# A change to a kernel

A Trainium2 kernel in raw Bass. Each change is traced through the code before it is run; then its result is given, and at the end why.

## The inputs

From the reference program:

~~~python
D_MODEL = 1024
BATCH = 1
SEQ = 128
DEPTH = 1
DEC_BATCH = 1
DEC_SEQ = 1024
PAST_LEN = 128
GRID_W = 64
MLA_HEADS = 4
MLA_NOPE = 128
MLA_ROPE = 64
MLA_QK = MLA_NOPE + MLA_ROPE
MLA_V = 128
Q_RANK = 512
KV_RANK = 256
ROPE_AXIS = MLA_ROPE // 2
ROPE_BASE = 10000.0
Q_BLOCK = 128
RET_HEADS = 4
RET_DK = 128
RET_DV = 128
RET_CHUNK = 128
IN_SIZES = (Q_RANK, KV_RANK, MLA_ROPE, RET_HEADS * RET_DK, RET_HEADS * RET_DK, RET_HEADS * RET_DV, RET_HEADS * RET_DV)
IN_DIM = Q_RANK + KV_RANK + MLA_ROPE + 2 * RET_HEADS * RET_DK + 2 * RET_HEADS * RET_DV
MIX_DIM = MLA_HEADS * MLA_V + RET_HEADS * RET_DV
PEER_HEADS = 8
PEER_QDIM = 256
PEER_HALF = PEER_QDIM // 2
N_KEYS = 128
N_EXPERTS = N_KEYS * N_KEYS
PEER_TOPK = 16
PEER_BLOCK = 128
EPS = 1e-6
kernel_name = "hybrid_mla_retention_peer_diffusion_step"
~~~

The reference program's inputs, by name, type and shape:

~~~text
x_prompt: float32 [1, 128, 1024]
x_sample: float32 [1, 1024, 1024]
c: float32 [1, 1024]
cache_ckv: float32 [1, 1, 128, 256]
cache_krope: float32 [1, 1, 128, 64]
state_ret: float32 [1, 1, 2, 4, 128, 128]
c_ctx: float32 [1024]
w_ada: float32 [1, 1024, 6144]
b_ada: float32 [1, 6144]
norm1_w: float32 [1, 1024]
w_in: float32 [1, 1024, 2880]
q_norm_w: float32 [1, 512]
w_uq: float32 [1, 512, 768]
kv_norm_w: float32 [1, 256]
w_ukv: float32 [1, 256, 1024]
q_head_norm_w: float32 [1, 192]
k_head_norm_w: float32 [1, 192]
ret_decay_logit: float32 [1, 2, 4]
ret_gn_w: float32 [1, 512]
w_out: float32 [1, 1024, 1024]
norm2_w: float32 [1, 1024]
w_pq: float32 [1, 1024, 2048]
sub_keys1: float32 [1, 128, 128]
sub_keys2: float32 [1, 128, 128]
u_table: float32 [1, 16384, 1024]
v_table: float32 [1, 16384, 1024]
~~~

## The kernel

This version passes the check below. Parts that the changes do not touch are left out, as marked.

~~~python
import itertools
import numpy as np
import concourse.bass as bass
from concourse import mybir
from contextlib import ExitStack
F32 = mybir.dt.float32
F32R = mybir.dt.float32r
U16 = mybir.dt.uint16
U32 = mybir.dt.uint32
BF16 = mybir.dt.bfloat16
F16 = mybir.dt.float16
ALU = mybir.AluOpType
# ... lines 13 to 16 left out
KD = D // P
TILES = 9
# ... lines 19 to 85 left out
        self.eng, self.sem, self.base, self.n = eng, sem, 0, 0
# ... lines 87 to 118 left out
def stage_modulation(nc, sem, m, keep, a):
    CHUNKS, ORDER = 8, (1, 0, 4, 3)
    QUARTERS, RING, DEPTH = 4, 4, 8
    UNITS, KU = QUARTERS * CHUNKS, KD // QUARTERS
# ... lines 123 to 125 left out
    sc_both, sc_upper, sel = keep.sc_both, keep.sc_upper, keep.sel
# ... lines 127 to 138 left out
    prow = m.ps("prow", [P, 2, 512])
# ... lines 140 to 144 left out
        sem(x) for x in ("sig_done", "cond_full", "sc_ready", "ada_hi_full", "ada_lo_full", "unit_done", "rows_done", "post_done"))
    mod_done = sem("mod_done")
    dve_a, act_a, lg_ready, ln_in, ln_out, rel_done = (
        sem(x) for x in ("dve_a", "act_a", "lg_ready", "ln_in", "ln_out", "rel_done"))
    ss, rms, rec, xn_full, turned, modulated_full, hi_full, lo_full = (
        sem(x) for x in ("first_ss", "first_rms", "first_rec", "first_xn", "first_turned", "first_mod", "first_hi", "first_lo"))
# ... lines 151 to 156 left out
    with nc.Block() as block:
        @block.sync
        def _(sp):
            def load(u):
                wait_count(sp, ada_lo_full, u - DEPTH + 1)
                c, q = divmod(u, QUARTERS)
# ... lines 163 to 165 left out
            for u in range(QUARTERS):
# ... lines 167 to 174 left out
            for u in range(QUARTERS, DEPTH):
# ... lines 176 to 194 left out
        def _(pe):
            def unit(u):
                (c, q), s = divmod(u, QUARTERS), u % RING
# ... lines 198 to 200 left out
                for k in range(KU):
                    kk = q * KU + k
                    nc.tensor.matmul(prow[0:4, c % 2, :], sc_both[:, kk, :], wa_hi[s][:, k, :], start=kk == 0, stop=False)
                    last = nc.tensor.matmul(prow[0:4, c % 2, :], sc_upper[:, kk, :], wa_lo[s][:, k, :], start=False, stop=kk == KD - 1)
# ... lines 205 to 211 left out
            def turn(t):
# ... lines 213 to 218 left out
            for c in range(CHUNKS):
                for q in range(QUARTERS):
                    unit(QUARTERS * c + q)
# ... lines 222 to 225 left out
                if c == 3:
                    turn(0)
                if c == 6:
                    turn(1)
            post(CHUNKS - 1)
        @block.vector
        def _(dve):
# ... lines 233 to 237 left out
            nc.vector.tensor_copy(sc_both[:, :, 0:2], scT[:])
            nc.vector.tensor_copy(sc_upper[:, :, 0:2], scT[:])
            nc.vector.tensor_sub(sc_upper[:, :, 2:4], scT[:], scT[:]).then_inc(cond_full, 1)
            dve.wait_ge(cond_full, 2)
            nc.vector.tensor_sub(sc_both[:, :, 2:4], scT[:], sc_both[:, :, 0:2].bitcast(F32)).then_inc(sc_ready, 1)
# ... lines 243 to 260 left out
            def biased(c):
                dve.wait_ge(unit_done, QUARTERS * (c + 1))
                dve.wait_ge(bias_in, 16)
                wait_count(dve, post_done, c - 2)
                nc.vector.tensor_add(mrow[c % 3], prow[0:4, c % 2, :], bias[:, at(c):at(c) + 512]).then_inc(rows_done, 1)
# ... lines 266 to 283 left out
                nc.vector.tensor_sub(keep.h_first[1][t][:], hT[:], keep.h_first[0][t][:].bitcast(F32)).then_inc(lo_full, 1)
            for c in range(CHUNKS):
                for q in range(QUARTERS):
                    residue(QUARTERS * c + q)
                    if c and q == 1:
                        biased(c - 1)
                if c == 1:
                    dve.wait_ge(rel_done, 1)
                    nc.vector.tensor_scalar(keep.dec[:, 2:4, :], keep.dec[:, 2:4, :], float(P ** -0.5), None, ALU.mult)
                if c == 2:
                    normalised(0)
                if c == 5:
                    columns_kept(0)
                    normalised(1)
                if c == 6:
                    halves(0)
            biased(CHUNKS - 1)
            halves(1)
            columns_kept(1)
        @block.scalar
        def _(act):
            act.wait_ge(small_in, 32)
            nc.scalar.activation(sig[:], cT[:], ACT.Sigmoid).then_inc(sig_done, 1)
            nc.scalar.activation(dk[:, 0, :], logit[:], ACT.Abs).then_inc(act_a, 1)
            act.wait_ge(act_a, 1)
            nc.scalar.activation(dk[:, 0, :], dk[:, 0, :], ACT.Exp, scale=-1.0).then_inc(ln_in, 1)
            act.wait_ge(ln_out, 1)
            nc.scalar.activation(dk[:, 4, :], dk[:, 1, :], ACT.Ln).then_inc(act_a, 1)
            def upper(u):
                act.wait_ge(raw_in[u % DEPTH], u // DEPTH * 16 + 16)
                wait_count(act, unit_done, u - RING + 1)
                nc.scalar.activation(wa_hi[u % RING][:], wada[u % DEPTH][:], ACT.Copy).then_inc(ada_hi_full, 1)
            def squares(t):
                act.wait_ge(x_in[t], 16)
                nc.scalar.activation(hT[:].rearrange("p k c -> p (k c)"), xt[t], ACT.Square, accum_out=st[t][:, 0:1]).then_inc(ss, 1)
                act.wait_ge(ss, t + 1)
                nc.scalar.activation(st[t][:, 1:2], st[t][:, 0:1], ACT.Sqrt, scale=1.0 / D, bias=keep.cols[:, 4:5]).then_inc(rms, 1)
            def modulated(t):
                act.wait_ge(turned, t + 1)
                act.wait_ge(mod_done, 1)
                wait_count(act, lo_full, t)
                c = 0 if t == 0 else 1
                for k in range(KD):
                    last = nc.scalar.activation(hT[:, k, :], pT[:, k, :], ACT.Identity, scale=keep.mod[:, 0, c, k:k + 1],
                                                bias=keep.mod[:, 1, c, k:k + 1])
                last.then_inc(modulated_full, 1)
            for u in range(UNITS):
                upper(u)
                if u == 3:
                    act.wait_ge(lg_ready, 1)
                    act.wait_ge(const_in, 80)
                    for n, (dirn, col) in enumerate(((0, 0), (1, 1), (0, 2), (1, 3))):
                        nc.scalar.activation(keep.dec[:, n, :], keep.log_decay[:, dirn * 4:dirn * 4 + 4], ACT.Exp, scale=keep.cols[:, col:col + 1])
                    nc.scalar.activation(keep.cdec[:], keep.log_decay[:], ACT.Exp, scale=keep.cols[:, 5:6]).then_inc(rel_done, 1)
                if u == 7:
                    squares(0)
                    squares(1)
                if u == 25:
                    modulated(0)
            modulated(1)
def stage_project(nc, sem, m, keep, a):
    CHUNKS, PARTS = IN_DIM // CHUNK, 4
    KP = KD // PARTS
    xt = [m.sb(f"xt{i}", [P, D]) for i in range(2)]
    xn = m.sb("xn", [P, D])
    hT = m.sb("hT", [P, KD, P])
    st = [m.sb(f"st{i}", [P, 3]) for i in range(2)]
    FIRST = 2
    h_hi = [*keep.h_first[0], *(m.sb(f"h_hi{t}", [P, KD, P], F32R) for t in range(FIRST, TILES))]
    h_lo = [*keep.h_first[1], *(m.sb(f"h_lo{t}", [P, KD, P], F32R) for t in range(FIRST, TILES))]
    zs = [m.sb(f"z_rows{i}", [P, CHUNK]) for i in range(3)]
    pT = m.ps("pT", [P, KD, P])
    prow, pgate = m.ps("gate_prow", [P, 2, 512]), m.ps("gate_sum", [P, 512])
    pz = [m.ps(f"pz{i}", [P, 512]) for i in range(3)]
    m_rows = m.sb("u_rows_more", [P, D])
    RING = EARLY_PIECES // 2
    as_columns = lambda x: x.rearrange("p (e k i) -> p e k i", e=4, k=PIECE)
    raws = [as_columns(x) for x in (xt[0][:], xt[1][:], xn[:], hT[:].rearrange("p k c -> p (k c)"))[0:RING]]
    flat = keep.pairsT[:].rearrange("p r t -> p (r t)")
    rows = [x.rearrange("p (f k d) -> p f k d", f=4, k=PIECE) for x in (*(flat[:, i * D:(i + 1) * D] for i in range(3)), m_rows[:])]
# ... lines 364 to 380 stand in the diff
    ss_done, rms_done, rstd_done, xn_full, T_full, mod_full, hi_full, h_full = (
        sem(x) for x in ("ss_done", "rms_done", "rstd_done", "xn_full", "T_full", "mod_full", "proj_hi_full", "h_full"))
    whi_full, w_full, z_full, z_read, ctx_in, waited = (
        sem(x) for x in ("whi_full", "w_full", "z_full", "z_read", "ctx_in", "split_waited"))
    xv = a["x"].rearrange("(t p) d -> t p d", p=P)
    w_in_v = a["w_in"].rearrange("(k p) n -> p k n", p=P)
    w_hi, w_lo = keep.w_hi, keep.w_lo
    uT = a["uT"].rearrange("(m a) p k i -> m (a p) k i", a=4).rearrange("m (x e) k i -> m x e k i", e=4)
    u_rows = keep.u_rows.rearrange("(m x f) (k d) -> m x f k d", x=P, f=4, k=KD)
    def columns(src, c, t):
        return src[(c - 1) * (EARLY_PIECES // 2) + t // 2][:, :, t % 2 * PIECE:t % 2 * PIECE + PIECE]
    def chunks(eng, body):
        body(0, 0)
        with eng.Fori(0, (CHUNKS - 1) // 2) as k:
            body(k * 2 + 1, 1)
            body(k * 2 + 2, 0)
    with nc.Block() as block:
        @block.sync
        def _(sp):
            def load(c, q):
                sp.wait_ge(w_full, c * PARTS + q - 1)
                sp.dma_start(keep.w_raw[q % 2][:], w_in_v[:, q * KP:(q + 1) * KP, bass.ds(c * CHUNK, CHUNK)]).then_inc(keep.w_in_in[q % 2], 16)
            def load_gate(u):
                c, q = divmod(u, QUARTERS)
                at = (2, 5)[c // 2] * D + c % 2 * 512
                wait_count(sp, gate_lo_full, u - RAWS + 1)
                sp.dma_start(gate_raw[u % RAWS], wv[:, q * 2:q * 2 + 2, at:at + 512]).then_inc(gate_raw_in[u % RAWS], 16)
            for t in range(FIRST, FIRST + 2):
                sp.dma_start(xt[t % 2][:], xv[t]).then_inc(x_in[t % 2], 16)
            for u in range(RAWS):
                load_gate(u)
            for q in range(2):
                load(1, q)
            for g, part in enumerate((2, 5)):
                sp.dma_start(gate_rows[:, g], a["b_ada"][part * D:(part + 1) * D].partition_broadcast(2)).then_inc(gate_bias_in, 16)
            for u in range(RAWS, GATES * QUARTERS):
                load_gate(u)
            sp.dma_start(keep.z1[:, CTX, Q_RANK:Q_RANK + KV_RANK], a["cache_ckv"]).then_inc(ctx_in, 16)
            sp.dma_start(keep.z1[:, CTX, Q_RANK + KV_RANK:Z_ATT], a["cache_krope"]).then_inc(ctx_in, 16)
            def load_keys(c, t):
                sp.wait_ge(turned, (c - 1) * EARLY_PIECES + t + 1)
                sp.dma_start(raws[t % RING], columns(uT, c, t)).then_inc(u_in[t % RING], 16)
            for q in range(2, PARTS):
                load(1, q)
            for g in range(2):
                sp.wait_ge(gate_kept, 2 * g + 2)
                sp.dma_start(keep.gate_dram[g], gate_rows[:, g]).then_inc(keep.gate_out, 16)
            sp.wait_ge(h_full, TILES)
            sp.wait_ge(keep.gate_out, 32)
            for tile, name in ((keep.kvn, "kv_norm"), (keep.wkh, "k_head_norm"), (keep.wqh, "q_head_norm")):
                sp.dma_start(tile[:], a[name].partition_broadcast(P)).then_inc(keep.norms_in, 16)
            sp.dma_start(keep.qncol[:], a["q_norm_cols"]).then_inc(keep.norms_in, 16)
            sp.dma_start(keep.w_uq, a["w_uq"].rearrange("(k p) n -> p k n", p=P)).then_inc(keep.uq_in, 16)
            with sp.Fori(1, CHUNKS - 1) as c:
                for t in range(EARLY_PIECES):
                    load_keys(c, t)
                    if t % 2 and t // 2 < PARTS:
                        load(c + 1, t // 2)
            for t in range(EARLY_PIECES):
                load_keys(CHUNKS - 1, t)
            sp.wait_ge(ctx_in, 32)
            for i in range(RING):
                sp.wait_ge(row_out[i], 16 * 2 * (CHUNKS - 1))
            for i in range(3):
                sp.wait_ge(z_out[i], 16 * 3 * (CHUNKS - 2))
        @block.gpsimd
# ... lines 447 to 454 stand in the diff
                    part, raw = slice(q * KP, (q + 1) * KP), keep.w_raw[q % 2]
                    pool.wait_ge(keep.w_in_in[q % 2], c * (PARTS // 2 * 16) + (q // 2 * 16 + 16))
                    pool.sem_inc(waited, 1)
                    nc.gpsimd.tensor_copy(w_hi[s][:, part, :], raw[:]).then_inc(whi_full, 1)
                    pool.wait_ge(whi_full, c * PARTS + q + 1)
# ... lines 460 to 471 stand in the diff
                split(k * 2 + 1, 1)
                split(k * 2 + 2, 0)
        @block.scalar
        def _(act):
            act.sem_inc(z_read, 3)
# ... lines 477 to 483 stand in the diff
            def modulated(t):
                act.wait_ge(T_full, t + 1)
                if t + 2 < TILES:
                    act.dma_start(xt[t % 2][:], xv[t + 2]).then_inc(x_in[t % 2], 16)
                wait_count(act, h_full, t)
                c = 0 if t == 0 else 1
                for k in range(KD):
# ... lines 491 to 496 stand in the diff
                nc.scalar.activation(gate_row[c % 2], prow[0:4, c % 2, :], ACT.Copy).then_inc(gate_row_full, 1)
            def evict(c, t):
                act.wait_ge(z_full, (c + 1) * TILES + t + 1)
                bank = pz[t % 3]
                if isinstance(c, int) and c < 2:
                    nc.scalar.activation(keep.z1[:, t, c * CHUNK:(c + 1) * CHUNK], bank[:, 0:CHUNK], ACT.Copy).then_inc(z_read, 1)
                    return
                if isinstance(c, int):
                    nc.scalar.activation(keep.z1[:, t, 2 * CHUNK:Z_ATT], bank[:, 0:CHUNK - CUT], ACT.Copy)
                    wait_count(act, z_out[t % 3], t // 3 * 16)
                    nc.scalar.activation(zs[t % 3][:, 0:CUT], bank[:, CHUNK - CUT:CHUNK], ACT.Copy).then_inc(z_read, 1)
                    act.wait_ge(z_read, c * TILES + t + 4)
                    act.dma_start(keep.z_dram[t][:, 0:CUT], zs[t % 3][:, 0:CUT]).then_inc(z_out[t % 3], 16)
                    return
                act.wait_ge(z_out[t % 3], c * 48 + (t // 3 * 16 - 96))
                nc.scalar.activation(zs[t % 3][:], bank[:, 0:CHUNK], ACT.Copy).then_inc(z_read, 1)
                act.wait_ge(z_read, c * TILES + t + 4)
                act.dma_start(keep.z_dram[t][:, bass.ds(c * CHUNK - Z_ATT, CHUNK)], zs[t % 3][:]).then_inc(z_out[t % 3], 16)
            def store_rows(c, t):
                act.wait_ge(turned, (c - 1) * EARLY_PIECES + (t + RING + 1))
                act.dma_start(columns(u_rows, c, t), rows[t % RING]).then_inc(row_out[t % RING], 16)
# ... lines 518 to 523 stand in the diff
                        squares(t + 1)
# ... lines 525 to 530 stand in the diff
            def late_chunk(c):
                for t in range(TILES):
                    evict(c, t)
                    if t < EARLY_PIECES:
                        store_rows(c, t)
            late_chunk(1)
            late_chunk(2)
            with act.Fori(3, CHUNKS) as c:
                late_chunk(c)
        @block.vector
        def _(dve):
            def normalised(t):
                s = t % 2
                dve.wait_ge(rms_done, t + 1)
                nc.vector.reciprocal(st[s][:, 2:3], st[s][:, 1:2]).then_inc(rstd_done, 1)
                dve.wait_ge(rstd_done, t + 1)
# ... lines 547 to 555 stand in the diff
                row = gate_rows[:, c // 2, gate_half(c)]
                nc.vector.tensor_add(row, pgate[0:2, :], row).then_inc(gate_kept, 1)
# ... lines 558 to 577 stand in the diff
            dve.sem_inc(turned, RING)
            def turn_rows(c):
                for t in range(EARLY_PIECES):
                    n, use = t % RING, (c - 1) * 2 + t // RING
                    dve.wait_ge(u_in[n], use * 16 + 16)
                    wait_count(dve, row_out[n], use * 16)
                    turned_piece(nc, rows[n], raws[n]).then_inc(turned, 1)
            turn_rows(1)
            with dve.Fori(2, CHUNKS) as c:
                turn_rows(c)
        @block.tensor
        def _(pe):
            pe.sem_inc(z_full, TILES)
            pe.sem_inc(T_full, FIRST)
            def transposed(t):
                pe.wait_ge(xn_full, t + 1)
                pe.wait_ge(mod_full, t)
                for k in range(KD):
                    last = nc.tensor.transpose(pT[:, k, :], xn[:, k * P:(k + 1) * P], keep.ident)
                last.then_inc(T_full, 1)
            def multiply(c, s, t):
                pe.wait_ge(z_read, c * TILES + t + 1)
                for k in range(KD):
                    for n, (h, w) in enumerate(((h_hi, w_hi), (h_hi, w_lo), (h_lo, w_hi))):
                        last = nc.tensor.matmul(pz[t % 3][:, 0:CHUNK], h[t][:, k, :], w[s][:, k, :], start=k == n == 0, stop=k == KD - 1 and n == 2)
                last.then_inc(z_full, 1)
            def gate_units(t):
                for u in UNITS_AT.get(t, ()):
                    c, q = divmod(u, QUARTERS)
                    pe.wait_ge(gate_lo_full, u + 1)
                    if q == 0:
# ... lines 609 to 616 stand in the diff
                    pe.wait_ge(gate_row_full, c + 1)
                    wait_count(pe, gate_kept, c)
                    nc.tensor.matmul(pgate[0:2, :], keep.sel[:, :, 0], gate_row[c % 2], start=True, stop=True).then_inc(gate_full, 1)
            def chunk(c, s):
                first = isinstance(c, int)
                pe.wait_ge(w_full, c * PARTS + PARTS)
                for t in range(TILES):
                    if first:
                        if FIRST <= t + 1 < TILES:
                            transposed(t + 1)
                        pe.wait_ge(h_full, t + 1)
                    multiply(c, s, t)
                    if first and c == 0:
                        gate_units(t)
            chunks(pe, chunk)
def stage_qkv(nc, named, m, keep, a):
    sem = lambda x: named("qkv_" + x)
    w_hi, w_lo = m.sb("uq_hi", [P, 4, HEADS * QK], F32R), m.sb("uq_lo", [P, 4, HEADS * QK], F32R)
    w_ukv = m.sb("w_ukv", [P, 2, HEADS * 2 * P])
    w_raw, qncol, kvn, wqh, wkh = keep.w_uq, keep.qncol, keep.kvn, keep.wqh, keep.wkh
    rope = m.sb("rope", [P, TILES + 1, 2, ROPE])
    st = [m.sb(f"qst{i}", [P, 8]) for i in range(4)]
    hst = [m.sb(f"hst{i}", [P, 3, 8]) for i in range(2)]
    cqT_hi, cqT_lo = ([m.sb(f"cqT_{x}{i}", [P, 4, P], F32R) for i in range(2)] for x in ("hi", "lo"))
    qs = [m.sb(f"qs{i}", [P, HEADS, QK]) for i in range(2)]
    ks = m.sb("ks", [P, HEADS, NOPE])
    k_rows, q_rows = m.sb("k_rows", [P, 2, 2, 2 * ROPE], F32R), m.sb("q_rows", [P, HEADS, 2, ROPE], F32R)
    scratch = keep.pairsT[:].rearrange("p r t -> p (r t)")
    sizes = {"q_sq": HEADS * QK, "k_sq": HEADS * NOPE, "z_sq": Q_RANK + ROPE, "ckvT": KV_RANK, "m1": HEADS * ROPE, "m2": HEADS * ROPE,
             "qr": HEADS * ROPE, "kr": HEADS * ROPE, "ckvn": KV_RANK}
    starts = dict(zip(sizes, itertools.accumulate(sizes.values(), initial=0)))
    q_sq, k_sq, z_junk, first_ckvT, m1, m2, qr, kr, ckvn = (scratch[:, starts[x]:starts[x] + sizes[x]] for x in sizes)
    ckvT = [first_ckvT.rearrange("p (a k) -> p a k", a=2), m.sb("ckvT1", [P, 2, P])[:]]
    by_head = lambda x: x.rearrange("p (h c) -> p h c", h=HEADS)
    ALL = TILES + 1
    kv_junk = keep.kn_hi[:, 0:2, CTX * P:ALL * P]
    km = keep.mix[:].rearrange("p t c -> p (t c)")[:, ALL * Z_ATT:ALL * (Z_ATT + ROPE)].rearrange("p (t c) -> p t c", c=ROPE)
    km_temps = [keep.early_v[:].rearrange("p t c -> p (t c)")[:, i * ALL * ROPE:(i + 1) * ALL * ROPE].rearrange("p (t c) -> p t c", c=ROPE)
                for i in range(3)]
    q_rest = keep.mix[:].rearrange("p t c -> p (t c)")[:, ALL * (Z_ATT + ROPE):ALL * (Z_ATT + ROPE) + HEADS * ROPE].bitcast(F32R)
    pcq = m.ps("pcq", [P, 4, P])
    pckv = m.ps("pckv", [P, 512])
    pq = m.ps("pq", [P, 2, 512])
    pkv = m.ps("pkv", [P, 2, 512])
    pf = [m.ps(f"pf{i}", [P, 4, P]) for i in range(2)]
    rope_in, ukv_in = sem("rope_in"), sem("ukv_in")
    uq_hi_full, uq_lo_full, first_turned = sem("uq_hi_full"), sem("uq_lo_full"), sem("first_turned")
    z_squares, z_rms, z_rec, ckvn_full, zT_full = (sem(x) for x in ("z_squares", "z_rms", "z_rec", "ckvn_full", "zT_full"))
    cq_hi_full, cq_lo_full, ckvT_full, q_full, kv_full = (sem(x) for x in ("cq_hi_full", "cq_lo_full", "ckvT_full", "q_full", "kv_full"))
    qs_full, ks_full, v_kept, q_squares, k_squares, q_sum, k_sum, head_sum, head_rms, head_rec = (
        sem(x) for x in ("qs_full", "ks_full", "v_kept", "q_squares", "k_squares", "q_sum", "k_sum", "head_sum", "head_rms", "head_rec"))
    k_ready, qn_done, q_turned, q_ready, kT_full, qT_full, rest_full = (
        sem(x) for x in ("k_ready", "qn_done", "q_turned", "q_ready", "kT_full", "qT_full", "rest_full"))
    kr_ready, k_split, k_rows_full, q_split, q_rows_full = (sem(x) for x in ("kr_ready", "k_split", "k_rows_full", "q_split", "q_rows_full"))
    kn_hi_kept, kn_lo_kept, k_rope_kept, qn_hi_kept, qn_lo_kept, q_rope_kept, rest_kept = (
        sem(x) for x in ("kn_hi_kept", "kn_lo_kept", "k_rope_kept", "qn_hi_kept", "qn_lo_kept", "q_rope_kept", "rest_kept"))
    q_out, zeros_full = [sem(f"q_out{i}") for i in range(2)], sem("zeros_full")
    km_done, cache_out = sem("km_done"), sem("cache_out")
    with nc.Block() as block:
        @block.sync
        def _(sp):
            sp.dma_start(rope[:], a["rope"]).then_inc(rope_in, 16)
            sp.dma_start(w_ukv[:], a["w_ukv"].rearrange("(k p) n -> p k n", p=P)).then_inc(ukv_in, 16)
            sp.dma_start(a["out"][3][0, 0], keep.z1[:, 0, Q_RANK + KV_RANK:Z_ATT]).then_inc(cache_out, 16)
            sp.wait_ge(ckvn_full, 1)
            sp.dma_start(a["out"][2][0, 0], ckvn).then_inc(cache_out, 16)
            sp.wait_ge(zeros_full, 1)
            for t in range(TILES - 2):
                for kept in (qn_hi_kept, qn_lo_kept, q_rope_kept, rest_kept):
                    sp.wait_ge(kept, t + 1)
                sp.dma_start(keep.q_dram[t], keep.q_halves[t % 2][:].bitcast(F32)).then_inc(q_out[t % 2], 16)
            sp.wait_ge(cache_out, 32)
            for i in range(2):
                sp.wait_ge(q_out[i], 16 * len(range(i, TILES - 2, 2)))
        @block.gpsimd
        def _(pool):
            def key_rows(t):
                pool.wait_ge(kr_ready, t + 1)
                four = kr.rearrange("p (a b c) -> p a b c", a=2, b=2)
                for b in range(2):
# ... lines 697 to 998 left out
def stage_attention(nc, sem, m, keep, a):
# ... lines 1000 to 1018 left out
        sem(x) for x in ("mid_full", "low_full", "last_full", "mid_kept", "low_kept", "last_kept"))
# ... lines 1020 to 1027 left out
    with nc.Block() as block:
# ... lines 1029 to 1046 left out
        def _(pe):
# ... lines 1048 to 1068 left out
            def turn(out, n, lo, hi):
# ... lines 1070 to 1083 left out
            for n in range(N):
                pe.wait_ge(p_full, n + 1)
                if whole(n):
                    wait_count(pe, mid_kept, late(n) - 1)
                    turn(ps_mid, n, 4, 8).then_inc(mid_full, 1)
                scores(n + 2, [0])
                wait_count(pe, o_read, n)
                turn(ps_low, n, 0, min(4, blocks(n))).then_inc(low_full, 1)
                scores(n + 2, [1])
                if whole(n):
                    pe.wait_ge(low_kept, n + 1)
                    turn(ps_low, n, 8, 9).then_inc(last_full, 1)
# ... lines 1096 to 1164 left out
def wait_count(eng, sem, count):
    if not isinstance(count, int) or count > 0:
        eng.wait_ge(sem, count)
def stage_retention(nc, sem, m, keep, a):
# ... lines 1169 to 1184 left out
    GATES = 4
    sg = [m.sb(f"sg{i}", [P, HV]) for i in range(GATES)]
# ... lines 1187 to 1203 left out
        sem(x) for x in ("ret_t1", "ret_a", "ret_aT", "ret_o", "ret_st", "sf_next", "gate_sig", "gate_silu"))
# ... lines 1205 to 1208 left out
        sem(x) for x in ("ret_stats", "ret_var", "ret_std", "ret_rec", "ret_on", "ret_mix", "fin_full", "st_out", "ret_mask"))
    zd = keep.z_dram
    def order(chain, early, turn):
# ... lines 1212 to 1215 left out
        turn(-1)
        for t in range(TILES):
            turn(t)
    nothing = lambda n: None
    with nc.Block() as block:
# ... lines 1221 to 1261 left out
        def _(pool):
# ... lines 1263 to 1279 left out
            def gate(t):
# ... lines 1281 to 1287 left out
                nc.gpsimd.tensor_mul(sg[t % GATES][:], sg[t % GATES][:], zt[t % SLOTS][:, 3].rearrange("p h c -> p (h c)")).then_inc(sg_full, 1)
                pool.wait_ge(sg_full, t * 2 + 1)
                nc.gpsimd.tensor_mul(sg[t % GATES][:], sg[t % GATES][:], gn[:]).then_inc(sg_full, 1)
            def turn(t):
# ... lines 1292 to 1296 left out
            order(chain, nothing, turn)
        @block.tensor
        def _(pe):
# ... lines 1300 to 1365 left out
            def turn(t):
# ... lines 1367 to 1370 left out
            order(chain, turned, turn)
            hold_clock(nc, keep, bank_a[:, 0:2, :], 13)
        @block.scalar
        def _(act):
# ... lines 1375 to 1399 left out
            def sigmoid(t):
# ... lines 1401 to 1403 left out
                wait_count(act, mix_done, t - GATES + 1)
                nc.scalar.activation(sg[t % GATES][:], zt[t % SLOTS][:, 3].rearrange("p h c -> p (h c)"), ACT.Sigmoid).then_inc(sig_full, 1)
# ... lines 1406 to 1411 left out
            def turn(t):
# ... lines 1413 to 1425 left out
            order(keep_mixed, copies, turn)
            deviation(TILES - 1)
        @block.vector
        def _(dve):
# ... lines 1430 to 1473 left out
            def turn(t):
# ... lines 1475 to 1491 left out
            def normalised(t):
# ... lines 1493 to 1503 left out
                nc.vector.tensor_mul(keep.mix[:, t, HV:2 * HV], on[:].rearrange("p h c -> p (h c)"), sg[t % GATES][:]).then_inc(mix_done, 1)
            order(chain, early, turn)
            normalised(TILES - 1)
            dve.wait_ge(mix_done, TILES)
def stage_scores(nc, sem, m, keep, a):
# ... lines 1509 to 1536 left out
    PLACES = len(wp)
# ... lines 1538 to 1543 left out
    READ = 3
    RAWS, ROWS, FIRST_PIECES = 3, 2, 9
    pieces = key_pieces()[-LATE_PIECES:]
    turned_at = lambda x: x.rearrange("p (e k c) -> p e k c", e=4, k=PIECE)
    raws = [turned_at(keep.pairsT[:].rearrange("p r t -> p (r t)")[:, i * D:(i + 1) * D]) for i in range(RAWS)]
# ... lines 1549 to 1552 left out
    u_in, row_out = [sem(f"late_keys_in{i}") for i in range(RAWS)], [sem(f"late_keys_out{i}") for i in range(ROWS)]
    turned, marks_full = sem("late_keys_turned"), sem("marks_full")
    sk_in, wp_in = sem("sk_in"), [sem(f"wp_in{i}") for i in range(PLACES)]
    wc_full, wc_read_a, wc_read_d = sem("wc_full"), sem("wc_read_a"), sem("wc_read_d")
    mx_full, mt_full, mT_full, mT_copied, po_full, x_in, x1_full, x1_out, ss, rms, rec, xn_full = (
        sem(x) for x in ("mx_full", "mt_full", "mT_full", "mT_copied", "po_full", "xt2_in", "x1_full", "x1_out", "ss2", "rms2", "rec2", "xn2_full"))
    ht_full, hs_full, h2_out, psc_full, sc_full, dve_t, e_in, e_out, pairs_full, pt_full, pairs_read, gated, idxf_full, step_full, hot_full, picked = (
        sem(x) for x in ("ht_full", "hs_full", "h2_out", "psc_full", "sc_full", "topk_dve", "e_in", "e_out",
                         "pairs_full", "pairsT_full", "pairs_read", "gated", "idxf_full", "step_full", "hot_full", "picked"))
# ... lines 1562 to 1567 left out
    GT, U_RING, ACT_RING = GROUP * P, 3, 4
# ... lines 1569 to 1576 left out
    with nc.Block() as block:
        @block.sync
        def _(sp):
            sp.dma_start(skT, a["keysT"]).then_inc(sk_in, 16)
            for g in range(G):
                wait_count(sp, wc_full, 2 * (g - PLACES + 1))
                sp.dma_start(wp[g % PLACES], wpv[g]).then_inc(wp_in[g % PLACES], 16)
# ... lines 1584 to 1612 left out
        def in_turns(eng, columns, scores, before, sort):
            before()
            def turn(t, projects=True, transposes=True, sorts=True):
# ... lines 1616 to 1619 left out
            turn(0, sorts=False)
            for t in range(1, READ):
                turn(t)
            with eng.Fori(READ, TILES - 2) as t:
                turn(t)
            turn(TILES - 2, transposes=False)
            turn(TILES - 1, projects=False, transposes=False)
            sort(TILES - 1)
        @block.gpsimd
        def _(pool):
# ... lines 1630 to 1635 left out
            def load_keys(p):
                if p < LATE_PIECES:
                    wait_count(pool, turned, p - RAWS + 1)
                    pool.dma_start(raws[p % RAWS], piece_of(uT, p)).then_inc(u_in[p % RAWS], 16)
            def store_keys(p):
                pool.wait_ge(turned, p + 1)
                pool.dma_start(piece_of(u_rows, p), rows[p % ROWS]).then_inc(row_out[p % ROWS], 16)
                load_keys(p + RAWS)
# ... lines 1644 to 1688 left out
            def before():
# ... lines 1690 to 1692 left out
                for p in range(RAWS):
# ... lines 1694 to 1706 left out
        def _(pe):
# ... lines 1708 to 1765 left out
            def before():
# ... lines 1767 to 1772 left out
                for g in range(G):
                    pe.wait_ge(wp_in[g % PLACES], 16 * (g // PLACES + 1))
                    for half in range(2):
# ... lines 1776 to 1781 left out
                        for k in range(4):
                            at = (half * 4 + k) * P
                            last = nc.tensor.matmul(bank[:, k, :], wp[g % PLACES][:, at:at + P], skT[:, g % 2, :], start=True, stop=True)
# ... lines 1785 to 1907 left out
        def _(dve):
# ... lines 1909 to 2002 left out
            def turn_keys(p):
                dve.wait_ge(u_in[p % RAWS], p // RAWS * 16 + 16)
                wait_count(dve, row_out[p % ROWS], p // ROWS * 16)
                turned_piece(nc, rows[p % ROWS], raws[p % RAWS]).then_inc(turned, 1)
# ... lines 2007 to 2043 left out
        self.nc, self.keep = nc, keep
# ... lines 2045 to 2056 left out
        nc, keep = self.nc, self.keep
# ... lines 2058 to 2085 left out
def stage_experts(nc, sem, m, keep, a):
    GT = GROUP * P
# ... lines 2088 to 2090 left out
    h_hi, h_lo = m.sb("h_hi", [P, KD, GT], F32R), m.sb("h_lo", [P, KD, GT], F32R)
# ... lines 2092 to 2129 left out
    AHEAD_AT = GROUPS * J - AHEAD
# ... lines 2131 to 2145 left out
        sem(x) for x in ("rows_used", "rows_gelu", "sums_done", "sparse_mul", "sparse_full", "sparse_out"))
# ... lines 2147 to 2150 left out
        sem(x) for x in ("h_hi_full", "h_lo_full", "uhi_full", "ulo_full", "vhi_full", "vlo_full", "a_full", "gelu_full",
                         "g_full", "ghi_full", "glo_full", "y_step", "y_tile", "y_mul", "y_full"))
# ... lines 2153 to 2158 left out
    def v_loaded(n, s):
        if not ahead(n):
            return v_in[s], used(n, s) * 16 + 16
        turn, place = divmod((n - AHEAD_AT) // 2, 2)
        return (v_in, u_in)[place][s], (AHEAD_AT // 2 + turn) * 16 + 16
# ... lines 2164 to 2172 left out
    def blocks(eng, g, pre, post, first=lambda: None, between=lambda: None, weights=lambda n, s: None, late=None, rest=lambda n: None, unroll=False, opened=False):
# ... lines 2174 to 2181 left out
        def turn(k, weighted):
# ... lines 2183 to 2193 left out
        def turns(lo, hi, weighted):
            if unroll:
                for k in range(lo, hi):
                    turn(k, weighted)
            else:
                with eng.Fori(lo, hi) as k:
                    turn(k, weighted)
# ... lines 2201 to 2203 left out
        last = J // 2 - 1 - (AHEAD // 2 + 1 if g == GROUPS - 1 else 0)
        turns(done, last, False)
        for k in range(last, J // 2 - 1):
            turn(k, False)
# ... lines 2208 to 2210 left out
    with nc.Block() as block:
        @block.sync
        def _(sp):
# ... lines 2214 to 2231 left out
            for g in range(GROUPS):
                def first():
                    if g == 0:
                        asked = 1
                        for b in range(BLOCKS):
# ... lines 2237 to 2240 left out
                            elif b in UV_BEHIND:
                                s, part = divmod(UV_BEHIND.index(b), 2)
# ... lines 2243 to 2264 left out
        def _(act):
# ... lines 2266 to 2279 left out
            def rounded_h(part):
                act.wait_ge(h_in, 16 * (H_PARTS.index(part) + 1))
                nc.scalar.activation(h_hi[:, part, :], h_lo[:, part, :].bitcast(F32), ACT.Copy).then_inc(h_hi_full, 1)
# ... lines 2283 to 2422 left out
        def _(dve):
# ... lines 2424 to 2472 left out
            def dot(part):
                j, s = divmod(part, SPARSE)
# ... lines 2475 to 2478 left out
            def weighted_sum(part):
                j, s = divmod(part, SPARSE)
# ... lines 2481 to 2506 left out
            for g in range(GROUPS):
# ... lines 2508 to 2542 left out
                if g:
                    dve.wait_ge(h_in, 16 * (len(H_PARTS) + 1))
                    dve.wait_ge(a_full, J)
                    nc.vector.tensor_copy(h_hi[:], raw).then_inc(h_hi_full, 1)
                dve.wait_ge(h_hi_full, g + len(H_PARTS))
                nc.vector.tensor_sub(h_lo[:], raw, h_hi[:].bitcast(F32)).then_inc(h_lo_full, 1)
# ... lines 2549 to 2560 left out
        def _(pe):
# ... lines 2562 to 2595 left out
            for g in range(GROUPS):
                def down(n, j, s):
# ... lines 2598 to 2601 left out
                    for k in range(KD):
                        nc.tensor.matmul(p_a[:, 0:GT], u_hi[s][:, k, :], h_hi[:, k, :], start=k == 0, stop=False)
                        nc.tensor.matmul(p_a[:, 0:GT], u_hi[s][:, k, :], h_lo[:, k, :], start=False, stop=False)
                    pe.wait_ge(ulo_full, n + 1)
                    for k in range(KD):
                        last = nc.tensor.matmul(p_a[:, 0:GT], u_lo[s][:, k, :], h_hi[:, k, :], start=False, stop=k == KD - 1)
# ... lines 2608 to 2645 left out
def build(nc, a, debug=None):
    with ExitStack() as stack:
        top = Mem(nc, stack)
        keep = Keep()
        def run(stage):
            taken = []
            def sem(name):
                taken.append(nc.alloc_semaphore(name=name))
                return taken[-1]
# ... lines 2655 to 2658 left out
        keep.grid = top.sb("grid", [P, 2, P])
        keep.ident = keep.grid[:, C_IDENT, :]
        keep.cols = top.sb("cols", [P, 6 + TOPK])
        keep.mod = top.sb("mod", [P, 4, 2, KD])
        keep.dec = top.sb("dec", [P, 4, HEADS])
        keep.cdec = top.sb("cdec", [P, 8])
        keep.log_decay = top.sb("log_decay", [P, 8])
        keep.pairsT = top.sb("pairsT", [P, 3, T])
        keep.experts, keep.dots, keep.shares = (keep.pairsT[:, r, 0:DENSE_AT].rearrange("p (s k) -> p s k", s=SPARSE) for r in range(3))
        keep.z_dram = nc.dram_tensor("z_spill", [TILES, P, Z_RET], F32).ap()
        keep.x1_dram = nc.dram_tensor("x1_spill", [TILES, P, D], F32).ap()
        keep.h2_dram = nc.dram_tensor("h2_spill", [P, KD, T], F32).ap()
        keep.w_dram = nc.dram_tensor("weights_spill", [DENSE // BLOCK, P, N_KEYS, BLOCK], F32).ap()
        keep.u_rows = nc.dram_tensor("u_rows", [N_EXPERTS, D], F32).ap()
        keep.w_in_in = [stack.enter_context(nc.semaphore(f"w_in_in{c}")) for c in range(2)]
        keep.act_dram = nc.dram_tensor("act_ahead", [AHEAD, P, GROUP * P], F32).ap()
        keep.gate_dram = nc.dram_tensor("gate_rows", [2, 2, D], F32).ap()
        keep.mix_dram = nc.dram_tensor("mix_rows", [TILES, P, D], F32).ap()
        keep.mix_out, keep.mix_last = (stack.enter_context(nc.semaphore(x)) for x in ("mix_out", "mix_last"))
        keep.q_dram = nc.dram_tensor("q_halves", [TILES - 2, P, 16, P], F32).ap()
        keep.gate_out = stack.enter_context(nc.semaphore("gate_out"))
        keep.uq_in, keep.norms_in = stack.enter_context(nc.semaphore("uq_in")), stack.enter_context(nc.semaphore("norms_in"))
        keep.w_out_in = stack.enter_context(nc.semaphore("w_out_in"))
        early = keep.pairsT[:].rearrange("p r t -> p (r t)")
        keep.kv_early = [early[:, n * 2 * HEADS * P:(n + 1) * 2 * HEADS * P].rearrange("p (a c) -> p a c", a=2) for n in range(2)]
        keep.chunk_early = early[:, 4 * HEADS * P:4 * HEADS * P + 4 * P].rearrange("p (n c) -> p n c", n=4)
        keep.state_early = early[:, 5 * HEADS * P:6 * HEADS * P]
        keep.ret_in = stack.enter_context(nc.semaphore("ret_in"))
        keep.mix = top.sb("mix", [P, TILES, D])
        keep.h_rows = keep.mix[:, 0:SPARSE]
        halves = keep.mix[:, 5:7].rearrange("p t c -> p (t c)").bitcast(F16)
        keep.index, keep.parts = (halves[:, i * 2 * DENSE:(i + 1) * 2 * DENSE].rearrange("p (r t) -> p r t", r=2) for i in range(2))
        keep.rest = keep.mix[:, 6, D // 2:D // 2 + GROUP * P]
        with ExitStack() as s1:
# ... lines 2693 to 2700 left out
            with ExitStack() as s2:
# ... lines 2702 to 2704 left out
                keep.sc_both, keep.sc_upper = m2.sb("sc_both", [P, KD, 4], F32R), m2.sb("sc_upper", [P, KD, 4], F32R)
# ... lines 2706 to 2764 left out
~~~

## The check

Each version is built for the chip and then run in the instruction-level simulator with its race detector on. The run must end, and the outputs must be finite and agree with the reference within bounds. A version can fail by a data race, a semaphore race, a deadlock, NaN or inf, wrong values, a read of memory that it has not written, or a refusal by the build. The simulator fills memory that was never written with NaN and refuses most reads of bytes that still belong to an earlier tile.

## Change 1, to the kernel above

~~~diff
--- before.py
+++ after.py
@@ -364,17 +364,17 @@
     u_in, row_out = [sem(f"rows_u_in{i}") for i in range(RING)], [sem(f"row_out{i}") for i in range(RING)]
     turned = sem("rows_turned")
     GATES, QUARTERS, RAWS = 4, 4, 4
-    UNITS_AT = {1: range(0, 3), 2: range(3, 6), 3: range(6, 9), 4: range(9, 12), 5: range(12, 14), 6: range(14, 16)}
+    PLACES, UNITS_AT = 3, {1: range(0, 3), 2: range(3, 6), 3: range(6, 9), 4: range(9, 12), 5: range(12, 15), 6: range(15, 16)}
     POSTS_AT, ROWS_AT, SUMS_AT = {3: 0, 4: 1, 5: 2, 7: 3}, {3: 0, 4: 1, 5: 2, 7: 3}, {4: 0, 5: 1, 7: 2}
     gate_raw = [keep.z1[:, 2 * i:2 * i + 2, CHUNK:CHUNK + 512] for i in range(RAWS)]
     in_halves = lambda x: x.rearrange("p (k c) -> p k c", k=2)
-    places = lambda w, h: [in_halves(w[1][:].rearrange("p k c -> p (k c)")[:, 3 * 512:5 * 512]), in_halves(h[TILES - 1][:].rearrange("p k c -> p (k c)"))]
+    places = lambda w, h: [in_halves(x) for x in (w[1][:].rearrange("p k c -> p (k c)")[:, 3 * 512:5 * 512], *(h[t][:].rearrange("p k c -> p (k c)") for t in (TILES - 1, TILES - 2)))]
     gate_hi, gate_lo = places(keep.w_hi, h_hi), places(keep.w_lo, h_lo)
     gate_row = [keep.z1[0:4, CTX, 0:512], keep.z1[0:4, TILES - 1, CHUNK:CHUNK + 512]]
     gate_rows = flat[0:2, 0:2 * D].rearrange("c (g d) -> c g d", g=2)
     gate_raw_in, gate_bias_in = [sem(f"gate_raw_in{i}") for i in range(RAWS)], sem("gate_bias_in")
-    gate_hi_full, gate_lo_full, gate_unit, gate_row_full, gate_full, gate_kept = (
-        sem(x) for x in ("gate_hi_full", "gate_lo_full", "gate_unit", "gate_row_full", "gate_full", "gate_kept"))
+    gate_hi_act, gate_hi_pool, gate_lo_full, gate_unit, gate_row_full, gate_full, gate_kept = (
+        sem(x) for x in ("gate_hi_act", "gate_hi_pool", "gate_lo_full", "gate_unit", "gate_row_full", "gate_full", "gate_kept"))
     wv = a["w_ada"].rearrange("(k p) n -> p k n", p=P)
     gate_half = lambda c: slice(c % 2 * 512, c % 2 * 512 + 512)
     x_in, z_out = [sem(f"x_in{i}") for i in range(2)], [sem(f"z_out{i}") for i in range(3)]
@@ -447,8 +447,8 @@
         def _(pool):
             def gate_upper(u):
                 pool.wait_ge(gate_raw_in[u % RAWS], u // RAWS * 16 + 16)
-                wait_count(pool, gate_unit, u - 1)
-                nc.gpsimd.tensor_copy(gate_hi[u % 2], gate_raw[u % RAWS]).then_inc(gate_hi_full, 1)
+                wait_count(pool, gate_unit, u - PLACES + 1)
+                nc.gpsimd.tensor_copy(gate_hi[u % PLACES], gate_raw[u % RAWS]).then_inc(gate_hi_pool, 1)
             def split(c, s, quarters=range(PARTS)):
                 pool.wait_ge(z_full, c * TILES)
                 for q in quarters:
@@ -460,12 +460,13 @@
                     nc.gpsimd.tensor_sub(w_lo[s][:, part, :], raw[:], w_hi[s][:, part, :].bitcast(F32)).then_inc(w_full, 1)
             pool.sem_inc(whi_full, PARTS)
             pool.sem_inc(w_full, PARTS)
-            for u in range(4):
+            for u in (1, 2):
                 gate_upper(u)
             split(1, 1, range(2))
             for u in range(4, GATES * QUARTERS):
-                gate_upper(u)
-            pool.wait_ge(gate_unit, GATES * QUARTERS - 1)
+                if u % PLACES:
+                    gate_upper(u)
+            pool.wait_ge(gate_unit, GATES * QUARTERS)
             split(1, 1, range(2, PARTS))
             split(2, 0)
             with pool.Fori(1, (CHUNKS - 1) // 2) as k:
@@ -477,7 +478,9 @@
             def squares(t):
                 s = t % 2
                 act.wait_ge(x_in[s], t // 2 * 16)
-                junk = h_hi[min(t, TILES - 2)][:].rearrange("p k c -> p (k c)")
+                junk = h_hi[t if t < TILES - 2 else t - 1][:].rearrange("p k c -> p (k c)")
+                if t == TILES - 1:
+                    act.wait_ge(gate_unit, GATES * QUARTERS - 1)
                 nc.scalar.activation(junk, xt[s][:], ACT.Square, accum_out=st[s][:, 0:1]).then_inc(ss_done, 1)
                 act.wait_ge(ss_done, t + 1)
                 nc.scalar.activation(st[s][:, 1:2], st[s][:, 0:1], ACT.Sqrt, scale=1.0 / D, bias=keep.cols[:, 4:5]).then_inc(rms_done, 1)
@@ -491,6 +494,10 @@
                     last = nc.scalar.activation(hT[:, k, :], pT[:, k, :], ACT.Identity, scale=keep.mod[:, 0, c, k:k + 1],
                                                 bias=keep.mod[:, 1, c, k:k + 1])
                 last.then_inc(mod_full, 1)
+            def gate_upper(u):
+                act.wait_ge(gate_raw_in[u % RAWS], u // RAWS * 16 + 16)
+                wait_count(act, gate_unit, u - PLACES + 1)
+                nc.scalar.activation(gate_hi[u % PLACES], gate_raw[u % RAWS], ACT.Copy).then_inc(gate_hi_act, 1)
             def gate_row_kept(c):
                 act.wait_ge(gate_unit, QUARTERS * (c + 1))
                 wait_count(act, gate_full, c - 1)
@@ -518,6 +525,7 @@
             for full in (ss_done, rms_done, mod_full):
                 act.sem_inc(full, FIRST)
             squares(FIRST)
+            gate_upper(0)
             for t in range(TILES):
                 if t >= FIRST:
                     if t + 1 < TILES:
@@ -525,6 +533,8 @@
                     modulated(t)
                 if t:
                     evict(0, t - 1)
+                if t in range(FIRST, 7):
+                    gate_upper(PLACES * (t - 1))
                 if t in ROWS_AT:
                     gate_row_kept(ROWS_AT[t])
             evict(0, TILES - 1)
@@ -547,9 +557,13 @@
                 wait_count(dve, T_full, t)
                 nc.vector.tensor_scalar(xn[:], xt[s][:], st[s][:, 2:3], None, ALU.mult).then_inc(xn_full, 1)
             def gate_lower(u):
-                dve.wait_ge(gate_hi_full, u + 1)
-                wait_count(dve, gate_unit, u - 1)
-                nc.vector.tensor_sub(gate_lo[u % 2], gate_raw[u % RAWS], gate_hi[u % 2].bitcast(F32)).then_inc(gate_lo_full, 1)
+                turn, place = divmod(u, PLACES)
+                if place:
+                    dve.wait_ge(gate_hi_pool, turn * 2 + place)
+                else:
+                    dve.wait_ge(gate_hi_act, turn + 1)
+                wait_count(dve, gate_unit, u - PLACES + 1)
+                nc.vector.tensor_sub(gate_lo[place], gate_raw[u % RAWS], gate_hi[place].bitcast(F32)).then_inc(gate_lo_full, 1)
             def gate_summed(c):
                 dve.wait_ge(gate_bias_in, 32)
                 dve.wait_ge(gate_full, c + 1)
@@ -558,20 +572,21 @@
             for full in (rstd_done, xn_full, hi_full, h_full):
                 dve.sem_inc(full, FIRST)
             normalised(FIRST)
-            for u in UNITS_AT[1][0:2]:
-                gate_lower(u)
+            gate_lower(0)
             for t in range(FIRST, TILES):
                 if t + 1 < TILES:
                     normalised(t + 1)
+                if t == FIRST:
+                    gate_lower(1)
+                    gate_lower(2)
                 dve.wait_ge(mod_full, t + 1)
-                if t == TILES - 1:
-                    dve.wait_ge(gate_unit, GATES * QUARTERS)
+                if t >= TILES - 2:
+                    dve.wait_ge(gate_unit, GATES * QUARTERS - 1)
                 nc.vector.tensor_copy(h_hi[t][:], hT[:]).then_inc(hi_full, 1)
                 dve.wait_ge(hi_full, t + 1)
                 nc.vector.tensor_sub(h_lo[t][:], hT[:], h_hi[t][:].bitcast(F32)).then_inc(h_full, 1)
-                if t in UNITS_AT:
-                    for u in ([UNITS_AT[1][2]] if t == FIRST else []) + [*UNITS_AT[t]]:
-                        gate_lower(u)
+                for u in UNITS_AT.get(t, ()):
+                    gate_lower(u)
                 if t in SUMS_AT:
                     gate_summed(SUMS_AT[t])
             gate_summed(GATES - 1)
@@ -609,8 +624,8 @@
                         wait_count(pe, gate_row_full, c - 1)
                     for k in range(2):
                         kk = q * 2 + k
-                        nc.tensor.matmul(prow[0:4, c % 2, :], keep.sc_both[:, kk, :], gate_hi[u % 2][:, k, :], start=kk == 0, stop=False)
-                        last = nc.tensor.matmul(prow[0:4, c % 2, :], keep.sc_upper[:, kk, :], gate_lo[u % 2][:, k, :], start=False, stop=kk == KD - 1)
+                        nc.tensor.matmul(prow[0:4, c % 2, :], keep.sc_both[:, kk, :], gate_hi[u % PLACES][:, k, :], start=kk == 0, stop=False)
+                        last = nc.tensor.matmul(prow[0:4, c % 2, :], keep.sc_upper[:, kk, :], gate_lo[u % PLACES][:, k, :], start=False, stop=kk == KD - 1)
                     last.then_inc(gate_unit, 1)
                 if t in POSTS_AT:
                     c = POSTS_AT[t]
~~~

### Trace

1. The diff, in order.
 - Setup: `PLACES = 3`; `UNITS_AT` moves unit 14 from t=6 to t=5. `places` gains a third place, h[7], in both hi and lo. `gate_hi_full` becomes `gate_hi_act` and `gate_hi_pool`.
 - Pool: `gate_upper` handles units 1, 2 and then only those with `u % PLACES` nonzero. The wait before the late split becomes `gate_unit` >= 16.
 - Scalar: the junk tile in `squares` changes and t=8 gains a wait. A new `gate_upper` runs units 0, 3, 6, 9, 12, 15.
 - Vector: `gate_lower` waits on one of two semaphores, the order of the first units changes, and t >= 7 waits for `gate_unit` >= 15.
 - Tensor: operands are indexed by `u % PLACES`.

2. Who rounds each unit? Scalar does 0 before its loop, then `PLACES * (t - 1)` for t = 2..6, which is 3, 6, 9, 12, 15. Pool does 1, 2, then 4, 5, 7, 8, 10, 11, 13, 14. Together they cover 0..15 once each.

3. Are the vector counts right? u=0 waits act >= 1 and u=1 waits pool >= 1. u=5 is turn 1, place 2, so pool >= 4, and unit 5 is pool's fourth. u=14 gives pool >= 10, which is unit 14's position. u=15 gives act >= 6, and unit 15 is the sixth on scalar. Each count names exactly its own unit.

4. Is a place overwritten while read? Unit u reuses the place of u-3, and all three writers wait `gate_unit` >= u-2, which means unit u-3 is complete. For u=3 that is 1, for u=9 it is 7, for u=15 it is 13. Tensor waits `gate_lo_full` >= u+1 before reading, so vector's read of the hi place also precedes that count. The increment is attached to the last matmul, and the Trainium skill states that matmuls complete in program order. This closes hi and lo.

5. Is a raw slot overwritten? `load_gate(u)` waits `gate_lo_full` >= u-3, so lower(u-4) is done, and that one waited for upper(u-4) on whichever engine ran it. Slot 0 serves units 0 (scalar, 16), 4 (pool, 32), 8 (pool, 48) and 12 (scalar, 64). Each refill follows the previous unit's wait, so no foreign increment can meet it.

6. Does place 0 collide with chunk 1 weights? IN_DIM is 512+256+64+2048 = 2880. The `CHUNK` line is left out, but the places' upper bound 5*512 = 2560 over KD=8 fits 320. Quarters 0 and 1 take flat columns 0..1279, while place 0 takes 1536..2559. Quarters 2 and 3 overlap it, but `pool.wait_ge(gate_unit, GATES * QUARTERS)` waits for all 16 units, unit 15 being the last in place 0. The old wait of 15 would have been too small; the new one matches.

7. Does place 2, h_hi[7]/h_lo[7], collide with its other users? `squares(7)` now writes h_hi[6]. It runs on scalar at t=6 ahead of `modulated(6)`, and vector writes h_hi[6] only after `mod_full` >= 7, so that junk is dead by then. `squares(8)` writes h_hi[7] after `gate_unit` >= 15, meaning unit 14, the last of place 2, is finished. Vector's copy into h_hi[7] follows both `gate_unit` >= 15 and `mod_full` >= 8, the latter after `squares(8)`. h_lo[7] follows on the same engine behind the same wait. h_hi[8] and h_lo[8] carry unit 13 at the latest, covered by 15.

8. Are the operands legal? `nc.scalar.activation(gate_hi[...], gate_raw[...], ACT.Copy)` has [P,2,512] on both sides, all in SBUF, written under the F32R view. `upper` in the modulation stage rounds ada weights by the same instruction form. The low part subtracts the stored high part, so any difference of rounding between scalar and pool is recovered. h flattens to 1024 columns, so `in_halves` yields 2 by 512.

9. Does the start deadlock? Scalar: squares(2), upper(0); at t=1 evict(0,0). Vector: normalised(2), lower(0), normalised(3), lower(1), lower(2). normalised(3) needs `T_full` >= 3 from transposed(2), which tensor issues at t=1 ahead of `gate_units(1)`. It also needs `rms_done` >= 4 from squares(3) at scalar t=2, reached after evict(0,0), which needs only tensor t=0. Tensor then gets `gate_lo_full` >= 3. Scalar upper(3) follows evict(0,1), which needs the t=1 multiply, and `gate_unit` >= 1. Pool's unit 4 follows split quarters 0 and 1, whose loads SP issues before gate load 4; their `w_full` thresholds 3 and 4 are met by the initial 4.

10. A middle trip, t=5. Scalar runs modulated(5), evict(0,4), upper(12) needing `gate_unit` >= 10 (tensor t=4), then row 2 needing 12 (also t=4). Vector lowers 12, 13, 14; pool's 14 needs 12, and lower(14) needs 12. Tensor's unit 12 has q=0 and needs `gate_row_full` >= 2, given at scalar t=4. Post 2 needs row count 3 and `gate_kept` >= 2; sum 1 on vector follows lower(14) and needs `gate_full` >= 2 from tensor t=4. No arrow points forward.

11. The end. At t=6 upper(15) needs `gate_unit` >= 13, met by tensor t=5. At t=7 scalar's new wait for 15 precedes squares(8) and modulated(7). Is unit 14 ever behind them? Moving unit 14 to t=5 puts it in tensor t=5, which needs only `h_full` >= 6 and transposed(6), neither depending on scalar t=7. Row 3 needs 16 from tensor t=6, whose lower(15) is in vector t=6. Post 3 at t=7 needs `gate_kept` >= 3, from vector t=7 sum 2, which needs `gate_full` >= 3 from tensor t=5. It drains.

12. Does late z1 use clash? Chunk 1 evictions into columns 320.. need chunk 1 matmuls, which need `w_full` behind pool's wait for 16, so every raw slot has been read.

13. Forecast. The riskiest new access is the scalar junk write and vector copy into h_hi[7], which was place 2. `act.wait_ge(gate_unit, GATES * QUARTERS - 1)` and the widened `t >= TILES - 2` wait order both after unit 14. No cycle, miscount or overlap was found, so the version is expected to pass.

Verdict before the run: it passes the check (chance of passing: 93 in 100).

### Result

The version passed the check. It also gave the right result on a Trainium2 chip.

## Why change 1 passed

A near version failed with a data race:

~~~text
RaceCondition: Single-core race (core 0)
WRITE(h_hi6) without proper synchronization with prior op READ(h_hi6) which is DVE instruction #111, but this WRITE is only synchronized with DVE instructions through #104.
Prior Instruction I-1662 : DVE TensorTensor wait:S[proj_hi_full]>=7 out=[dt.float32r@h_lo6_set:[[1024, 128], [1, 1024]]] in=[dt.float32@hT_set:[[1024, 128], [1, 1024]], dt.float32@h_hi6_set:[[1024, 128], [1, 1024]]] op=AluOpType.subtract  update:S[h_full]++1
[cut]
~~~

From that version to this one:

~~~diff
--- before.py
+++ after.py
@@ -479,5 +479,7 @@
                 s = t % 2
                 act.wait_ge(x_in[s], t // 2 * 16)
-                junk = h_hi[min(t, TILES - 3)][:].rearrange("p k c -> p (k c)")
+                junk = h_hi[t if t < TILES - 2 else t - 1][:].rearrange("p k c -> p (k c)")
+                if t == TILES - 1:
+                    act.wait_ge(gate_unit, GATES * QUARTERS - 1)
                 nc.scalar.activation(junk, xt[s][:], ACT.Square, accum_out=st[s][:, 0:1]).then_inc(ss_done, 1)
                 act.wait_ge(ss_done, t + 1)
~~~

The easiest place to break is the scratch output of `squares(8)`, which scalar runs at t=7 before `modulated(7)`. The rule from the code: a scratch tile that scalar writes must have no unfinished reader or writer that scalar has not waited for.

In the near version `h_hi[min(t, TILES - 3)]` sent `squares(8)` to h_hi[6]. Vector reads that tile in `tensor_sub(h_lo[6], hT, h_hi[6])`. Scalar's wait for that subtraction, `wait_count(act, h_full, t)` with t=7, stands only inside `modulated(7)`, after `squares(8)`. The message names this read: `h_lo6_set`, `wait:S[proj_hi_full]>=7`, DVE #111, while the write is ordered only through #104. The part of the message shown does not name the write. In the printed code only `squares(6)`, `squares(7)`, `squares(8)` and vector's own copy write h_hi[6] in the near version, and of these only `squares(8)` comes after that read in the program, so it is the write.

In the passing version `h_hi[t if t < TILES - 2 else t - 1]` gives h_hi[6] to `squares(7)`, before `modulated(6)` lets vector fill it, and h_hi[7] to `squares(8)`. h_hi[7] is also gate place 2, last used by unit 14. `act.wait_ge(gate_unit, GATES * QUARTERS - 1)` waits for 15, so unit 14's matmuls are complete. Its vector read came earlier, because tensor waits `gate_lo_full` >= 15 first. Vector fills h_hi[7] only after `mod_full` >= 8, behind `squares(8)` on scalar. The h_hi[7] junk without that wait was not run.

The trace in hindsight. Step 7 decided it: it placed `squares(7)` in h_hi[6] and `squares(8)` in h_hi[7], and closed both with the `mod_full` and `gate_unit` counts.

Step 11 is false where it says that unit 14's place in tensor t=5 "needs only `h_full` >= 6 and transposed(6)". The unit also needs `gate_lo_full` >= 15, hence pool's unit 14 and `gate_unit` >= 12, and `multiply` needs `z_read` >= 6. All of these are met before scalar t=7, so the conclusion stands.

Step 6 and the column number in step 12 rest on `CHUNK`, whose line is left out; 320 was inferred. The passing run leaves no doubt open for the simulator about cycles or overlaps, and the chip run gave the right result.

To carry over. When a scratch output is moved to another tile because its old one gained a new user, check the last reader of the new tile against the waits that the writing engine has passed at that point, not those it passes later in the same trip.
